# A change to a kernel

A Trainium2 kernel in Tile. Each change is traced through the code before it is run; then its result is given, and at the end why.

## The inputs

From the reference program:

~~~python
D_MODEL = 1024
BATCH = 1
SEQ = 1024
DEPTH = 2
GRID_W = 64
CTX_LEN = 256
NORM_EPS = 1e-6
ROPE_BASE = 10000.0
Q_BLOCK = 128
MLA_HEADS = 6
MLA_Q_RANK = 256
MLA_KV_RANK = 128
MLA_NOPE = 64
MLA_ROPE = 32
MLA_V = 64
MLA_WIDTH = MLA_HEADS * MLA_V
MLA_SCALE = (MLA_NOPE + MLA_ROPE) ** -0.5
SWA_HEADS = 6
SWA_KV_HEADS = 2
SWA_REP = SWA_HEADS // SWA_KV_HEADS
SWA_HEAD_DIM = 64
SWA_WINDOW = 128
SWA_WIDTH = SWA_HEADS * SWA_HEAD_DIM
SWA_SCALE = SWA_HEAD_DIM ** -0.5
CONV_CH = 256
CONV_K = 3
MIX_WIDTH = MLA_WIDTH + SWA_WIDTH + CONV_CH
IN_SPLITS = (MLA_Q_RANK, MLA_KV_RANK, MLA_ROPE, SWA_WIDTH, SWA_KV_HEADS * SWA_HEAD_DIM, SWA_KV_HEADS * SWA_HEAD_DIM, CONV_CH, CONV_CH, CONV_CH)
IN_WIDTH = sum(IN_SPLITS)
N_EXPERTS = 16
EXPERT_FF = 512
EC_CAPACITY_FACTOR = 2
N_MOD = 6
DEPTH_2 = 1
HEAD_DIM = 64
ROPE_THETA = 10000.0
F32 = jnp.float32
A_HEADS = 4
A_QK = HEAD_DIM
A_V = 2 * HEAD_DIM
A_QBLOCK = 128
B_HEADS = 4
B_DK = HEAD_DIM // 2
B_DV = HEAD_DIM
C_HEADS = 4
def setup_inputs(seed=0):
    out = dict(first_inputs(seed))
    for name, value in second_inputs(seed + 1).items():
        if name != "x":
            out[name + "_2"] = value
    return out
def setup_inputs(seed=0):
    import zlib
    import numpy as np
    out = dict(_drawn_inputs(seed))
    spreads = {}
    factors = {'norm1_g': 4.068,
     'mla_q_norm_g': 8.0,
     'mla_kv_norm_g': 8.0,
     'swa_sink': 8.0,
     'norm2_g': 4.836,
     'norm1_g_2': 7.752,
     'norm2_g_2': 4.635,
     'diff_lambda_2': 3.752,
     'diff_sub_g_2': 8.0,
     'gla_w_decay_2': 3.201,
     'gla_b_decay_2': 7.338,
     'gla_norm_g_2': 8.0,
     'na_rel_bias_2': 64.0,
     'b_router_group_2': 7.837,
     'b_router_expert_2': 8.0,
     'final_g_2': 8.946}
    for name, (base, spread) in spreads.items():
        noise = np.random.default_rng([zlib.crc32(name.encode()), seed]).standard_normal(out[name].shape)
        drawn = base * np.exp(spread * noise) if base else spread * noise
        out[name] = jnp.asarray(drawn.astype(out[name].dtype))
    for name, factor in factors.items():
        out[name] = (out[name] * factor).astype(out[name].dtype)
    return out
~~~

## The kernel

This version passes the check below. Parts that the changes do not touch are left out, as marked.

~~~python
import itertools
import math
from contextlib import ExitStack
import numpy as np
import concourse.bass as bass
import concourse.tile as tile
from concourse import mybir
from concourse.bass import ds
from concourse.masks import make_identity
F32 = mybir.dt.float32
F32R = mybir.dt.float32r
BF16 = mybir.dt.bfloat16
I32 = mybir.dt.int32
U32 = mybir.dt.uint32
AF = mybir.ActivationFunctionType
ALU = mybir.AluOpType
AX = mybir.AxisListType
PSUM = bass.MemoryType.PSUM
DRAM = bass.MemoryType.DRAM
P = 128
D = 1024
KD = D // P
# ... lines 23 to 27 left out
LT = NL // P
# ... lines 29 to 32 left out
CAP = 96
OVER = 21
LISTS = N_EXP2 + OVER
# ... lines 36 to 41 left out
def constants():
# ... lines 43 to 48 left out
    tok = np.concatenate([cos, cos, -sin, sin], -1)
# ... lines 50 to 74 left out
    oh = np.zeros((32, 64, 64))
    for d in range(31):
        oh[d] = (kc - qc) == d - 15
    start = np.clip(qc - 8, 0, 48)
    oh[31] = np.where((kc >= start) & (kc < start + 16), 0.0, MASKED)
# ... lines 80 to 92 left out
class Builder:
    def __init__(self, ctx, tc, I, C, out):
        self.ctx, self.tc, self.nc, self.I, self.C, self.out = ctx, tc, tc.nc, I, C, out
# ... lines 96 to 116 left out
    def pool(self, name, bufs=1, **kw):
# ... lines 118 to 140 left out
        V = self.nc.vector
# ... lines 142 to 153 left out
        for _ in range(3):
# ... lines 155 to 162 left out
    def columns(self, pool, psum, rows, name):
# ... lines 164 to 166 left out
        at = 0
# ... lines 168 to 190 left out
    def modulation(self, mod, ct, w, b, groups, raw, s, psum, tag="macc", hold=False):
# ... lines 192 to 209 left out
        acc, bias = [], []
# ... lines 211 to 235 left out
    def norm_all(self, order, src, rows, ht, s, raw, bank, cols, pre=None, ahead=False, given=None):
        nc = self.nc
        n = len(order)
        X, R, state = {}, {}, {}
# ... lines 240 to 269 left out
        def scales(i0):
            ss, w, two = R.pop((i0, "s"))
            r = self.rstd(s, ss[:, 0, :w], w, D, "n2" if two else "n", ss[:, 1, :w] if two else None)
            keep = s.tile([P, 2], F32, name="nr", bufs=3)
# ... lines 274 to 389 left out
    def feature_jobs(self, jobs, ht, s, ps, width=P, parts=1):
        todo = [(f, j) for f, js in jobs for j in js]
        raws, W = {}, {}
# ... lines 393 to 442 left out
        nc, I = self.nc, self.I
# ... lines 444 to 675 left out
        nc, I, d = self.nc, self.I, self.d1
# ... lines 677 to 707 left out
    def mla(self, li, full, mix, fill):
        nc, I, d = self.nc, self.I, self.d1
# ... lines 710 to 714 left out
        with self.pool("a1") as s, self.pool("a1p", space=PSUM) as ps:
# ... lines 716 to 718 left out
                return ps.tile([P, 512], F32, name="S", tag="S", bufs=4)
            fill = fill(s, bank) if fill else iter(())
            kh = [[s.tile([96, NT], F32R, name=f"kh{b}{i}") for i in range(2)] for b in range(2)]
            V = s.tile([P, TT, 6, P], F32R, name="V")
# ... lines 723 to 784 left out
            def scores(i):
                kind, h, t = U[i]
                sA = [sbank() for j in range(3 if kind == "L" else 2)]
                if kind == "L":
                    tk = slice(t * P, (t + 1) * P)
                    S = [(0, sA[0]), (512, sA[1]), (1024, sA[2][:, :256])]
# ... lines 791 to 801 left out
                else:
                    S = []
# ... lines 804 to 869 left out
            def push(i):
                kind, h, t = U[i]
                u = st[i]
                if kind == "C":
                    def run():
# ... lines 875 to 943 left out
        nc, I, d = self.nc, self.I, self.d1
# ... lines 945 to 995 left out
    def wo_prep(self, w_o, **side):
# ... lines 997 to 1000 left out
        def parts(pool, width=D, bufs=2, eng=None):
# ... lines 1002 to 1023 left out
    def swa(self, li, full, mix, xsrc):
        nc, I, d, a2 = self.nc, self.I, self.d1, self.a2t
# ... lines 1026 to 1029 left out
        with self.pool("a2") as s, self.pool("a2p", space=PSUM) as ps:
# ... lines 1031 to 1036 left out
            H = [(t, g, hh) for g in range(2) for t in q_tiles for hh in range(3)]
            st, un = {}, {}
            def scores(i):
# ... lines 1040 to 1044 left out
                S = ps.tile([P, 1024], F32, name="S", tag="S", bufs=2)
# ... lines 1046 to 1094 left out
            def sinks(i):
# ... lines 1096 to 1099 left out
                nc.scalar.activation(es, es, AF.Exp)
# ... lines 1101 to 1104 left out
            def tail(i):
# ... lines 1106 to 1114 left out
                nc.gpsimd.tensor_tensor(y, x[:, :, 0:64], v["r"].unsqueeze(2).to_broadcast([P, 3, 64]), op=ALU.mult)
                self.store(mixv[:, t, 384 + 192 * g:576 + 192 * g], y)
            n = len(H)
            extra = list(a2["later"])
# ... lines 1119 to 1155 left out
    def out_stage(self, tiles, mix_load, nt_major, group, xs, xd, h2d, router, handler, name="o", first=None, early=None, rush=True, ready=None):
# ... lines 1157 to 1162 left out
        with es:
            s = es.enter_context(self.pool(name + "s"))
            ps = es.enter_context(self.pool(name + "p", space=PSUM))
            G, X, M, MT, Y, H = {}, {}, {}, {}, {}, {}
            def bank():
                return ps.tile([P, 4, P], F32, name="tr", tag="tr", bufs=3)
            def fetch(i):
                t = tiles[i]
                x = s.tile([P, D], F32, name="x", bufs=4)
                M[i] = mix_load(s, t)
# ... lines 1173 to 1190 left out
            def mtr(i):
                m, cvt = M.pop(i)
# ... lines 1193 to 1259 left out
            if ready:
                X[0], M[0] = ready
# ... lines 1262 to 1305 left out
    def ec_route(self, dst):
        nc = self.nc
        def handler(s, lg, t, lt):
# ... lines 1309 to 1312 left out
            def b():
                nb = s.tile([P, 1], F32, name="ecnb", bufs=2)
                nc.vector.reduce_max(nb, v["l"], axis=AX.X, negate=True)
                e = v["e"] = s.tile([P, 16], F32, name="ece", bufs=2)
                den = s.tile([P, 1], F32, name="ecd", bufs=2)
                nc.scalar.activation(e, v["l"], AF.Exp, bias=nb, accum_out=den)
# ... lines 1319 to 1326 left out
    def topk_lat(self, aff, val, idx):
        nc = self.nc
        for r in range(16):
            c = slice(8 * r, 8 * r + 8)
            nc.vector.max(out=val[:, c], in_=aff)
            nc.vector.max_index(out=idx[:, c], in_max=val[:, c], in_values=aff)
            if r < 15:
                nc.vector.match_replace(out=aff, in_to_replace=val[:, c], in_values=aff, imm_value=-1.0)
            yield
    def topk_merge(self, s, val, idx, n, psum, keep):
# ... lines 1337 to 1340 left out
        tr = psum()
# ... lines 1342 to 1345 left out
        rev = psum()
        nc.tensor.matmul(rev[:, 0:32], lhsT=self.anti, rhs=both[:, :, 32:48], start=True, stop=True)
        ge = s.tile([P, 16], I32, name="tkg")
        nc.vector.tensor_tensor(ge, both[:, 0, 0:16], rev[:, 0:16], op=ALU.is_ge)
        vT = keep.tile([P, 16], F32, name="vT")
# ... lines 1351 to 1353 left out
        nc.vector.copy_predicated(pick, ge, both[:, 1, 0:16])
        iT = keep.tile([P, 16], I32, name="iT")
        nc.vector.tensor_copy(iT, pick)
        self.top = (vT, iT)
    def topk_ctx(self, aff, s, psum, keep):
        nc = self.nc
        val = s.tile([16, 32], F32, name="tcv")
        idx = s.tile([16, 32], U32, name="tci")
        for r in range(4):
            c = slice(8 * r, 8 * r + 8)
            nc.vector.max(out=val[:, c], in_=aff)
            nc.vector.max_index(out=idx[:, c], in_max=val[:, c], in_values=aff)
            if r < 3:
                nc.vector.match_replace(out=aff, in_to_replace=val[:, c], in_values=aff, imm_value=-1.0)
            yield
        both = s.tile([16, 2, 4, 32], F32, name="tcb")
        nc.vector.tensor_copy(both[:, 0], val.unsqueeze(1).to_broadcast([16, 4, 32]))
        nc.vector.tensor_copy(both[:, 1], idx.unsqueeze(1).to_broadcast([16, 4, 32]))
        tr = psum()
        nc.tensor.transpose(tr[:, 0:16], both[:, 0].rearrange("p a b -> p (a b)"), self.ident[:16, :16])
        nc.tensor.transpose(tr[:, 16:32], both[:, 1].rearrange("p a b -> p (a b)"), self.ident[:16, :16])
        vT = keep.tile([P, 16], F32, name="vTc")
# ... lines 1376 to 1378 left out
        gi = keep.tile([P, 4], I32, name="gic")
        for j in range(4):
            nc.vector.tensor_copy(gi[32 * j:32 * j + 32], rep[32 * j:32 * j + 32].rearrange("p (g j) -> p j g", j=4)[:, j, :])
        si = keep.tile([P, 16], I32, name="sic")
        nc.vector.tensor_scalar(si, rep, 4.0, self.quarter, op0=ALU.mult, op1=ALU.add)
        self.topc = (vT, gi, si)
        yield
    def gather(self, out, table, idx):
        self.got = self.nc.gpsimd.indirect_dma_start(out=out, out_offset=None, in_=table,
                                                     in_offset=bass.IndirectOffsetOnAxis(ap=idx, axis=0))
    def scatter_add(self, table, idx, in_):
        self.nc.gpsimd.indirect_dma_start(out=table, out_offset=bass.IndirectOffsetOnAxis(ap=idx, axis=0),
                                          in_=in_, in_offset=None, compute_op=ALU.add)
    def experts(self, s, ps, mats, idx, gate, xt, h2, gate_row, small=None):
        nc = self.nc
        n, m, order, R, fetch = mats.n, mats.m, mats.order, mats.R, mats.fetch
        W, XT, ACC, HID = {}, {}, {}, {}
        def split(j, half, eng=None):
# ... lines 1397 to 1405 left out
            eng.tensor_tensor(lo, r[:, c], hi.bitcast(F32), op=ALU.subtract)
            W[j, half] = (hi, lo)
# ... lines 1408 to 1428 left out
        def gu(e, kind, j, half):
            if half == 0:
                ACC[e, kind] = ps.tile([P, 512], F32, name="gu", tag="gu", bufs=3)[:m]
            acc, (hi, lo) = ACC[e, kind], W.pop((j, half))
# ... lines 1433 to 1450 left out
        def down(e, j, half):
            if half == 0:
                ACC[e] = [ps.tile([P, 512], F32, name="y", tag="y", bufs=2)[:m] for _ in range(2)]
            h, (hi, lo) = HID[e, "t"], W.pop((j, half))
# ... lines 1455 to 1460 left out
        def finish(e):
            yo = last.pop() if last else s.tile([m, D], F32, name="yo", bufs=2)
            for i in range(2):
                c = slice(512 * i, 512 * i + 512)
                nc.vector.scalar_tensor_tensor(yo[:, c], ACC[e][i], gate(e), gb[:m, c], op0=ALU.mult, op1=ALU.mult)
# ... lines 1466 to 1491 left out
        for j, (kind, e) in enumerate(order):
# ... lines 1493 to 1532 left out
    def block1_tail(self, li, xsrc, xl, xc, mod, mix, update_ctx, fill):
        nc, I = self.nc, self.I
        h2 = self.dram(f"h2_{li}", [NL, D])
        h2c = self.dram(f"h2c_{li}", [NC_, D]) if update_ctx else None
        lat = list(range(CT, TT))
        row = lambda r, i: self.mrow(mod, r, i)
        with self.pool("keep", side="right") as keep, self.pool("early", side="right") as early:
            aff = keep.tile([48, NL // 2], F32, name="aff")
            nc.gpsimd.memset(aff, -1.0)
            val = keep.tile([48, P], F32, name="tkv")
            idx = keep.tile([48, P], U32, name="tki")
            affc = keep.tile([16, NC_], F32, name="affc")
# ... lines 1545 to 1565 left out
            raws, at = [], iter(range(KD))
            def part_load():
                k = next(at, None)
# ... lines 1569 to 1574 left out
            for i, _ in enumerate(og):
# ... lines 1576 to 1583 left out
            with self.pool("mo") as s, self.pool("mop", space=PSUM) as ps:
# ... lines 1585 to 1589 left out
                run = self.experts(s, ps, mats, lambda e: self.top[1][:, e:e + 1], lambda e: self.top[0][:, e:e + 1], xl, h2, row(0, 5), small)
                bank = lambda: ps.tile([P, 4, P], F32, name="tr", tag="tr", bufs=2).rearrange("p a b -> p (a b)")
                done = itertools.count()
                def step():
# ... lines 1594 to 1601 left out
                    if k == 3:
                        next(run)
# ... lines 1604 to 1606 left out
                self.topk_merge(keep, val, idx, NL // 2, bank, keep)
                for _ in range(4):
                    step()
                next(run)
                if update_ctx:
                    for _ in self.topk_ctx(affc, keep, bank, keep):
# ... lines 1613 to 1615 left out
                next(run)
                self.mark("moe")
                for _ in run:
                    yield
    def project2(self, xsrc, mod, fill, after):
        nc, I = self.nc, self.I
        w_in = I["w_in_2"][0]
        ctx2 = I["ctx_2"][0]
        d = self.d2 = {"qa": self.dram("qa", [512, NT]), "ka": self.dram("ka", [512, NT]), "va": self.dram("va", [NT, 512]),
                       "qn": self.dram("qn", [256, NT]), "kn": self.dram("kn", [256, NT]), "vn": self.dram("vn", [NT, 256]),
                       "r": self.dram("rb", [NL, 256]), "mix": self.dram("mix2", [NL, D])}
        lat = list(range(CT, TT))
# ... lines 1628 to 1630 left out
        with es:
# ... lines 1632 to 1638 left out
            g = {"V": g_.tile([P, TT, 256], F32, name="V")}
# ... lines 1640 to 1644 left out
            def weights(c0, o0, n, room=raw):
# ... lines 1646 to 1648 left out
                return lambda eng: eng.tensor_tensor(lo, rv, hi.bitcast(F32), op=ALU.subtract)
# ... lines 1650 to 1663 left out
            for f, eng in zip(rest, (nc.vector, nc.gpsimd, nc.vector)):
# ... lines 1665 to 1667 left out
            for i, t in enumerate(order):
# ... lines 1669 to 1696 left out
            for f in (norm, fill):
                for _ in f:
                    pass
# ... lines 1700 to 1714 left out
            for i, _ in enumerate(feat):
# ... lines 1716 to 1751 left out
    def gla(self, g, gs, bank, psu):
        nc, I, C = self.nc, self.I, self.C
        V, k, q, gl = (g[n] for n in ("V", "k", "q", "gl"))
# ... lines 1755 to 1758 left out
        tri = s1.tile([P, 2, P], F32, name="tri")
        self.load(tri, C["tri"][:, 0:2, :])
# ... lines 1761 to 1764 left out
        self.load(wd[32:33, :], I["gla_b_decay_2"][0].rearrange("a n -> (a n)").unsqueeze(0))
        s = s1
        B = [s.tile([P, NT], F32, name=f"B{e}") for e in range(2)]
        S = [s.tile([P, LT, 64], F32, name=f"S{e}") for e in range(2)]
        t1 = ExitStack()
        z_ = t1.enter_context(self.pool("g2z", side="right"))
        yield
        for t0 in range(0, TT, 4):
# ... lines 1773 to 1783 left out
            nc.scalar.activation(az[:, :w], az[:, :w], AF.Exp, scale=-1.0)
# ... lines 1785 to 1787 left out
            nc.vector.tensor_tensor(zm[:, :w], zm[:, :w], az[:, :w], op=ALU.subtract)
            yield
            yield
            for e in range(2):
                acc = flat()
                for t in range(w):
                    nc.tensor.matmul(acc[:, t * P:(t + 1) * P], lhsT=zm[:, t, e * P:(e + 1) * P], rhs=tri[:, e, :], start=True, stop=True)
# ... lines 1795 to 1797 left out
        for e in range(2):
# ... lines 1799 to 1801 left out
            nc.scalar.activation(ee, end, AF.Exp)
            kt = z_.tile([P, TT, P], F32, name="kt", bufs=1)
            nc.gpsimd.tensor_tensor(kt, end.unsqueeze(2).to_broadcast([P, TT, P]), bv, op=ALU.subtract)
            yield
            nc.scalar.activation(kt, kt, AF.Exp)
# ... lines 1807 to 1816 left out
            order = list(range(TT)) if e == 0 else [1, 0] + list(range(TT - 1, CT - 1, -1))
            prev = None
            for i, t in enumerate(order[:-1]):
# ... lines 1820 to 1825 left out
                if i % 8 == 7 or i == TT - 2:
                    for j in range(i - i % 8, i + 1):
                        nxt = order[j + 1]
                        dst = S[e][:, nxt - CT, :] if nxt >= CT else z_.tile([P, 64], F32, name="sx", bufs=2)
# ... lines 1830 to 1837 left out
        t1.close()
# ... lines 1839 to 1847 left out
        H = LT // 2
        for c0 in (0, H):
            hl = slice(c0 * P, (c0 + H) * P)
            hk = slice(NC_ + c0 * P, NC_ + (c0 + H) * P)
            rt = s.tile([P, H, 256], F32, name="rt", bufs=1)
            self.load(rt, self.d2["r"][hl].rearrange("(t p) n -> p t n", p=P))
            A = s.tile([P, H, 4, P], F32, name="A", bufs=1)
            qx = []
            for e in range(2):
                x = s.tile([P, H * P], F32, name=f"qx{e}", bufs=1)
                nc.scalar.activation(x, B[e][:, hk], AF.Exp)
                nc.gpsimd.tensor_tensor(x, x, q[:, hl], op=ALU.mult)
                qx.append(x)
            rv = rt.rearrange("p t (h n) -> p (t h) n", n=64)
            nc.gpsimd.tensor_tensor(rv, rv, gg.unsqueeze(1).to_broadcast([P, 4 * H, 64]), op=ALU.mult)
# ... lines 1863 to 1871 left out
            yield from products(k[:, hk], q[:, hl], lambda a, acc: nc.vector.tensor_tensor(a, acc, d2.unsqueeze(1).to_broadcast([P, H, P]), op=ALU.mult))
            bf, bb = B[0][:, hk], B[1][:, hk]
            pend = None
            for li, b in enumerate(LEVELS):
                E = s.tile([P, 2, H * P], F32, name="E", bufs=2)
                def v(x):
                    return x.rearrange("p (g two n) -> p g two n", two=2, n=b)
                f, bk, eq, ek = v(bf), v(bb), v(E[:, 0]), v(E[:, 1])
                shape = [P, H * P // (2 * b), b]
                rf = f[:, :, 0, b - 1:b].to_broadcast(shape)
                rb = bk[:, :, 1, 0:1].to_broadcast(shape)
                nc.gpsimd.tensor_tensor(eq[:, :, 1, :], f[:, :, 1, :], rf, op=ALU.subtract)
                nc.gpsimd.tensor_tensor(eq[:, :, 0, :], bk[:, :, 0, :], rb, op=ALU.subtract)
                nc.vector.tensor_tensor(ek[:, :, 0, :], rf, f[:, :, 0, :], op=ALU.subtract)
                nc.vector.tensor_tensor(ek[:, :, 1, :], rb, bk[:, :, 1, :], op=ALU.subtract)
# ... lines 1887 to 1889 left out
                nc.scalar.activation(E, E, AF.Exp)
                nc.gpsimd.tensor_tensor(E[:, 0], E[:, 0], q[:, hl], op=ALU.mult)
                nc.vector.tensor_tensor(E[:, 1], E[:, 1], k[:, hk], op=ALU.mult)
                yield
                pend = products(E[:, 1], E[:, 0], lambda a, acc, li=li: nc.vector.copy_predicated(a, lm[:, li, :].unsqueeze(1).to_broadcast([P, H, P]), acc))
# ... lines 1895 to 1897 left out
            for h in range(4):
                hs = slice(32 * h, 32 * h + 32)
                u = flat()
                for c in range(H):
# ... lines 1902 to 1904 left out
                    for j in range(2):
                        nc.tensor.matmul(dst, lhsT=qx[j][hs, cs], rhs=S[j][hs, c0 + c, :], start=False, stop=j == 1, tile_position=(32 * h, 0))
# ... lines 1907 to 1913 left out
            nc.vector.reduce_sum(ss, sq.rearrange("p (h n) -> p h n", n=64), axis=AX.X)
# ... lines 1915 to 1917 left out
            nc.gpsimd.tensor_tensor(ov, ov, r.unsqueeze(2).to_broadcast([P, 4 * H, 64]), op=ALU.mult)
            nc.vector.tensor_tensor(o, o, rt, op=ALU.mult)
            self.store(self.d2["mix"][hl, 512:768].rearrange("(t p) n -> p t n", p=P), o)
# ... lines 1921 to 1925 left out
        nc, I = self.nc, self.I
# ... lines 1927 to 1947 left out
    def na_prep(self):
# ... lines 1949 to 1972 left out
        def split(h, kr, qr):
# ... lines 1974 to 1977 left out
            nc.gpsimd.tensor_tensor(K[1], kr, K[0].bitcast(F32), op=ALU.subtract)
            nc.gpsimd.tensor_tensor(Q[64:128], qr, Q[0:64].bitcast(F32), op=ALU.subtract)
        cur = loads(0)
        V = a["V"] = s.tile([P, TT, 256], F32, name="V")
# ... lines 1982 to 1991 left out
    def neighborhood(self, prep, fill):
# ... lines 1993 to 1995 left out
        with self.pool("nal", side="right") as s, self.pool("nap", space=PSUM) as ps:
# ... lines 1997 to 1999 left out
            def scores(i):
# ... lines 2001 to 2006 left out
                S = [ps.tile([P, 512], F32, name="S", tag="S", bufs=4) for _ in range(2)]
                K, Q = a["K"][h], a["Q"][h]
                for o, k0, w in ((S[0][:, 0:256], 0, 256), (S[0][:, 256:512], kb, 256), (S[1][:, :n - 256], kb + 256, n - 256)):
                    for j in range(2):
                        nc.tensor.matmul(o, lhsT=Q[:, tk], rhs=K[j][:, k0:k0 + w], start=j == 0, stop=j == 1)
                T = s.tile([P, 832], F32, name="T", bufs=4)
                nc.scalar.activation(T[:, 0:256], S[0][:, 0:256], AF.Copy, scale=0.125)
                nc.vector.scalar_tensor_tensor(T[:, 256:512], S[0][:, 256:512], 0.125, bm[:, 0:256], op0=ALU.mult, op1=ALU.add)
                nc.vector.scalar_tensor_tensor(T[:, 512:256 + n], S[1][:, :n - 256], 0.125, bm[:, 256:n], op0=ALU.mult, op1=ALU.add)
                nm = s.tile([P, 1], F32, name="nm", bufs=4)
                nc.vector.reduce_max(nm, T[:, :256 + n], axis=AX.X, negate=True)
                st[i] = dict(T=T, nm=nm, n=256 + n, r0=r0)
            def expo(i):
                u = st[i]
                l = s.tile([P, 1], F32, name="l", bufs=4)
                nc.scalar.activation(u["T"][:, :u["n"]], u["T"][:, :u["n"]], AF.Exp, bias=u["nm"], accum_out=l)
                u["l"] = l
            def trans(i):
                u = st[i]
                pt = u["pt"] = s.tile([P, 7, P], F32, name="pt", bufs=2)
                T = u["T"]
# ... lines 2028 to 2031 left out
                for b0, b1 in ((0, 4), (4, 6 + last)):
                    tr = ps.tile([P, 4, P], F32, name="tr", tag="tr", bufs=2)
                    for b in range(b0, b1):
                        w = min(P, u["n"] - b * P)
                        nc.tensor.transpose(tr[:w, b - b0, :], T[:, b * P:b * P + w], self.ident)
# ... lines 2037 to 2076 left out
    def diff_prep(self):
        nc, I, d = self.nc, self.I, self.d2
# ... lines 2079 to 2103 left out
            V = a["V"][h] = s.tile([P, TT, P], F32, name="V", bufs=2)
# ... lines 2105 to 2107 left out
        lam, pr = tmp[:, 0:256], tmp[:, 256:384].rearrange("p (a n) -> p a n", a=2)
# ... lines 2109 to 2116 left out
        nc.vector.tensor_tensor(pr, lv[:, :, 0, :], lv[:, :, 1, :], op=ALU.mult)
        ls = s.tile([P, 2], F32, name="ls")
        nc.vector.reduce_sum(ls, pr, axis=AX.X)
        nc.scalar.activation(ls, ls, AF.Exp)
        nlam = a["nlam"] = s.tile([P, 1], F32, name="nlam")
        nc.vector.tensor_tensor(nlam, ls[:, 1:2], ls[:, 0:1], op=ALU.subtract)
        nc.vector.tensor_scalar(nlam, nlam, -lam_init, None, op0=ALU.add)
        nc.vector.tensor_scalar(gs, gs, 1.0 - lam_init, None, op0=ALU.mult)
        for h in range(4):
# ... lines 2126 to 2131 left out
            nc.gpsimd.tensor_tensor(kl, x, kh.bitcast(F32), op=ALU.subtract)
            yield
            a["K"][h] = K = [[s.tile([P, NT], F32R, name=f"K{m}{i}", bufs=2) for i in range(2)] for m in range(2)]
            for m in range(2):
                for i, src in enumerate((kh, kl)):
# ... lines 2137 to 2141 left out
            for m in range(2):
                u, z = slice(64 * m, 64 * m + 64), slice(64 - 64 * m, 128 - 64 * m)
                nc.gpsimd.tensor_copy(Q[m][u], xq[u])
                nc.gpsimd.tensor_tensor(Q[m][z], xq[u], Q[m][u].bitcast(F32), op=ALU.subtract)
# ... lines 2146 to 2151 left out
    def diff_attention(self, prep, fill):
        nc, I = self.nc, self.I
        mix, a = self.d2["mix"], self.a4t
        with self.pool("dal") as s, self.pool("dap", space=PSUM) as ps:
# ... lines 2156 to 2159 left out
            def scores(i, m, mid=None):
# ... lines 2161 to 2163 left out
                S = [ps.tile([P, 512], F32, name="S", tag="S", bufs=5) for _ in range(3)]
                nm = s.tile([P, 3], F32, name=f"nm{m}", bufs=2)
                for c in range(3):
# ... lines 2167 to 2169 left out
                    for j in range(2):
                        nc.tensor.matmul(S[c][:, :w], lhsT=a["Q"][h][m][:, tk], rhs=a["K"][h][m][j][:, k0:k0 + w], start=j == 0, stop=j == 1)
                    nc.vector.reduce_max(nm[:, c:c + 1], S[c][:, :w], axis=AX.X, negate=True)
# ... lines 2173 to 2175 left out
                u[m] = (S, nb)
            def expo(i, m):
                u = st[i]
                S, nb = u[m]
                p = s.tile([P, NT], F32, name=f"p{m}", bufs=2)
                l = s.tile([P, 3], F32, name=f"l{m}", bufs=3)
                for c in range(3):
                    k0, w = 512 * c, 512 if c < 2 else 256
                    nc.scalar.activation(p[:, k0:k0 + w], S[c][:, :w], AF.Exp, bias=nb, scale=0.125, accum_out=l[:, c:c + 1])
                u[m] = (p, l)
            def combine(i):
# ... lines 2187 to 2189 left out
                nc.vector.reduce_sum(l[:, 0:1], l0, axis=AX.X)
                nc.vector.reduce_sum(l[:, 1:2], l1, axis=AX.X)
# ... lines 2192 to 2196 left out
            def trans(i, *parts):
                u = st[i]
                if 0 in parts:
                    u["pt"] = s.tile([P, TT, P], F32, name="pt", bufs=2)
                pt = u["pt"]
                for b0 in parts:
# ... lines 2203 to 2229 left out
            def norm(h, ts, r, w):
                os_ = O[h][0][:, ts]
                nc.gpsimd.tensor_tensor(os_, os_, r.unsqueeze(2).to_broadcast([P, w, P]), op=ALU.mult)
                nc.gpsimd.tensor_tensor(os_, os_, gs.unsqueeze(1).to_broadcast([P, w, P]), op=ALU.mult)
# ... lines 2234 to 2263 left out
                    expo(i + 1, 0)
                    scores(i + 1, 1, lambda: mid(i))
                else:
                    mid(i)
                if 0 <= i - 2 < n:
                    values(i - 2, 4, TT)
                if i + 1 < n:
                    expo(i + 1, 1)
                more(3, U[min(i + 1, n - 1)][0])
                next(fill, None)
                yield
            for f in late:
                f()
    def hier_steps(self, s, keep, LG, C_):
        nc = self.nc
        V = nc.vector
# ... lines 2280 to 2335 stand in the diff
            V.tensor_scalar(den, e2, 1.0, None, op0=ALU.add)
# ... lines 2337 to 2376 stand in the diff
        T = self.hier
        iota, tri, tok1 = C_["iota"], C_["tri"], C_["tok1"]
        pos, ex, oh = T["pos"], T["ex"], T["oh"]
        cn = psum()[:, :32]
        nc.tensor.matmul(cn, lhsT=tri[:, 3, :], rhs=T["cum"][:, LT], start=True, stop=True)
        yield
        cnt = s.tile([P, 32], F32, name="cnt")
        V.tensor_copy(cnt, cn)
        ob = s.tile([P, 33], F32, name="nov")
        V.memset(ob, 0.0)
        for j in range(1, -(-NL // CAP)):
            V.scalar_tensor_tensor(ob[:, 1:33], cnt, float(CAP) * j + 0.5, ob[:, 1:33], op0=ALU.is_gt, op1=ALU.add)
        yield
        for st in (1, 2, 4, 8, 16):
            nb = s.tile([P, 33], F32, name=f"ob{st}")
            V.tensor_copy(nb, ob)
# ... lines 2393 to 2398 left out
        pr = s.tile([P, LT, 32], F32, name="opr")
        for j in range(2):
            V.tensor_tensor(pr, oh[:, j], ob[:, 0:32].unsqueeze(1).to_broadcast([P, LT, 32]), op=ALU.mult)
            V.reduce_sum(bj, pr, axis=AX.X)
            V.tensor_tensor(bj, bj, ex[:, j], op=ALU.subtract)
            V.tensor_scalar(bj, bj, float(N_EXP2 - 1), None, op0=ALU.add)
            V.scalar_tensor_tensor(bj, pos[:, j], CAP - 0.5, bj, op0=ALU.is_gt, op1=ALU.mult)
            V.tensor_tensor(bj, bj, ex[:, j], op=ALU.add)
            V.scalar_tensor_tensor(bj, bj, float(CAP), pos[:, j], op0=ALU.mult, op1=ALU.add)
            V.tensor_copy(si[:, j], bj)
            V.tensor_scalar(pair[:, j, :, 0], tok1, -1.0, None, op0=ALU.add)
            V.tensor_copy(pair[:, j, :, 1], T["gate"][:, j])
            yield
        cmp = s.tile([P, OVER, 32], F32, name="cmp")
        V.tensor_tensor(cmp, ob[:, 1:33].unsqueeze(1).to_broadcast([P, OVER, 32]),
                        iota[:, 0:OVER].unsqueeze(2).to_broadcast([P, OVER, 32]), op=ALU.is_le)
        ov = s.tile([P, OVER], F32, name="ov")
        V.reduce_sum(ov, cmp, axis=AX.X)
        V.tensor_scalar(ov, ov, float(N_EXP2 - 1), None, op0=ALU.min)
        ove = self.ove = keep.tile([P, OVER + 1], I32, name="OVE")
# ... lines 2419 to 2421 left out
        for j in range(2):
            for t in range(LT):
                nc.gpsimd.indirect_dma_start(out=lists, out_offset=bass.IndirectOffsetOnAxis(ap=si[:, j, t:t + 1], axis=0),
                                             in_=pair[:, j, t, :], in_offset=None)
                for _ in range(3):
                    yield
    def block2_tail(self, xsrc, mod):
        nc, I, C = self.nc, self.I, self.C
        h2 = self.dram("h2b", [NL + P, D])
        x3 = self.x3 = self.dram("x3", [NL + P, D])
        lists = self.lists = self.dram("lists", [LISTS * CAP, 2])
        mix = self.d2["mix"]
        row = lambda i: self.mrow(mod, 0, i)
        keep = self.ctx.enter_context(self.pool("rk"))
        C_ = {n: keep.tile([P] + sh, F32, name="c" + n) for n, sh in (("iota", [P]), ("tri", [4, P]), ("tok1", [LT]), ("pad1", [1]))}
        up, down = I["w_expert_up_2"][0], I["w_expert_down_2"][0]
        mats = _Matrices(self, N_EXP2, CAP, lambda e: (up[e, :, 0:512], up[e, :, 512:1024], down[e]))
        mats.room(self.ctx.enter_context(self.pool("early")), 3)
# ... lines 2440 to 2463 stand in the diff
                self.load(rt[:, :, 4:36], I["w_router_expert_2"][0].rearrange("(k p) n -> p k n", p=P))
            def rows_in(s, t):
                m = s.tile([P, D], F32, name="m", bufs=2)
                self.load(m, mix[t * P:(t + 1) * P, :])
                return m, None
            rows = lambda x: (lambda t: x[t * P:(t + 1) * P, :])
            first = lambda t, x: nc.vector.scalar_tensor_tensor(x, x, self.rs2[:, t:t + 1], fg, op0=ALU.mult, op1=ALU.mult)
            og = self.out_stage(list(range(LT)), rows_in, 8,
                                lambda t: (0, row(2), row(4), row(3), I["norm2_g_2"][0]), lambda t: xsrc(t + CT), rows(x3), rows(h2),
                                (rt_load, 36), handler, "u", first, lambda: self.load(fg, self.bcast(I["final_norm_g"])))
            next(og)
            for n in C_:
                self.load(C_[n], C[n])
            init = hr.tile([CAP, OVER, 2], F32, name="init")
            self.load(init, C["list0"])
            self.store(lists[N_EXP2 * CAP:].rearrange("(b p) c -> p b c", p=CAP), init)
            zt = hr.tile([P, D], F32, name="zt")
            nc.gpsimd.memset(zt, 0.0)
            self.store(h2[NL:], zt)
            self.store(x3[NL:], zt)
            rb = keep.tile([P, 36], F32, name="rb")
            self.load(rb[:, 0:4], self.bcast(I["b_router_group_2"][0]))
            self.load(rb[:, 4:36], self.bcast(I["b_router_expert_2"][0]))
            for i, _ in enumerate(og):
                if i % 4 == 0:
                    next(run[0], None)
                    next(run[0], None)
                if i % 4 == 1 and i // 4 <= len(mats.slots):
                    with self.tc.issue_after(self.last.ins):
# ... lines 2493 to 2500 stand in the diff
            mats.room(s, 2)
            mats.fetch(len(mats.slots))
            bank = lambda: ps.tile([P, 4, P], F32, name="tr", tag="tr", bufs=2).rearrange("p a b -> p (a b)")
            over = self.hier_over(hv, keep, bank, lists, C_)
            for i, _ in enumerate(self.experts(s, ps, mats, lambda e: tok[:, e:e + 1], lambda e: gate[:, e:e + 1], x3, h2, row(5))):
                if i >= 4:
                    next(over, None)
                yield
    def overflow(self, mod):
        nc, I = self.nc, self.I
        ove = self.ove
        up, down = I["w_expert_up_2"][0], I["w_expert_down_2"][0]
        ov = self.lists[N_EXP2 * CAP:].rearrange("(b p) c -> b p c", p=CAP)
        nov = nc.values_load(ove[0:1, OVER:OVER + 1], min_val=0, max_val=OVER)
        with self.pool("of") as s, self.pool("ofp", space=PSUM) as ps, self.tc.For_i(0, nov, 1) as i:
            e = nc.values_load(ove[0:1, ds(i, 1)], engines=[mybir.EngineType.SP], min_val=0, max_val=N_EXP2 - 1)
            gb = s.tile([P, D], F32, name="gb")
            self.load(gb, self.bcast(self.mrow(mod, 0, 5)))
            rw = s.tile([CAP, 2], F32, name="rw")
            self.load(rw, ov[ds(i, 1)].rearrange("o p c -> (o p) c"))
            ti = s.tile([CAP, 1], I32, name="ti")
            nc.vector.tensor_copy(ti, rw[:, 0:1])
            xg = s.tile([CAP, D], F32, name="xg")
            self.gather(xg, self.dbg["h2b"], ti)
            def turn(src, n, name):
                pair = [s.tile([P, n, CAP], F32R, name=name + x) for x in "hl"]
                for b in range(0, n, 4):
                    tr = ps.tile([P, 4, P], F32, name="tr")
                    for q in range(4):
                        nc.tensor.transpose(tr[:, q, :CAP], src[:, (b + q) * P:(b + q + 1) * P], self.ident[:CAP, :CAP])
                    self.split(pair[0][:, b:b + 4], pair[1][:, b:b + 4], tr[:, :, :CAP])
                return pair
            def weights(w):
                k = w.shape[0] // P
# ... lines 2535 to 2538 left out
            def product(x, w, c, n, name):
                acc = ps.tile([P, 512], F32, name=name)[:CAP]
# ... lines 2541 to 2545 left out
            h = s.tile([CAP, 512], F32, name="h")
# ... lines 2547 to 2550 left out
            yo = s.tile([CAP, D], F32, name="yo")
            for m in range(2):
                c = slice(512 * m, 512 * m + 512)
                nc.vector.scalar_tensor_tensor(yo[:, c], product(hT, wd, c, 4, f"y{m}"), rw[:, 1:2], gb[:CAP, c], op0=ALU.mult, op1=ALU.mult)
            self.scatter_add(self.x3, ti, yo)
    def last_norm(self):
        nc = self.nc
        with self.pool("fn") as s:
            fg = s.tile([P, D], F32, name="fg")
            self.load(fg, self.bcast(self.I["final_g_2"]))
            X = [s.tile([P, D], F32, name=f"x{t}") for t in range(LT)]
# ... lines 2562 to 2577 left out
class _Tagged:
    def __init__(self, pool, n, tag=None):
        self.pool, self.n, self.tag = pool, n, tag
    def tile(self, shape, dtype, name=None, tag=None, **kw):
        return self.pool.tile(shape, dtype, name=name, tag=self.tag or tag, bufs=self.n)
class _Small:
    def __init__(self, b, s, ps, xc, h2c, gate, vT, gi, si):
        self.b, self.s, self.ps, self.xc, self.h2c, self.vT, self.gi, self.si = b, s, ps, xc, h2c, vT, gi, si
        self.gb = s.tile([P, 256], F32, name="gbc")
        for j in range(4):
            r = gate[256 * j:256 * j + 256]
            b.load(self.gb[32 * j:32 * j + 32], bass.AP(tensor=r.tensor, offset=r.offset, ap=[[0, 32]] + [list(x) for x in r.ap]))
        self.x, self.acc, self.hid = {}, {}, {}
        self.last = None
        self.fetch(0)
    def fetch(self, q):
        if q < 4:
            self.g = self.s.tile([P, D], F32, name="xgc", bufs=1)
            self.b.gather(self.g, self.h2c, self.gi[:, q:q + 1])
# ... lines 2597 to 2625 left out
        acc, x, w = self.acc[e], self.x[e // 4], raw.rearrange("p (k n) -> p k n", k=KD)
# ... lines 2627 to 2640 left out
        acc = self.ps.tile([P, 512], F32, name="y", tag="y", bufs=2)
# ... lines 2642 to 2651 left out
class _Matrices:
# ... lines 2653 to 2658 left out
        self.slots, self.R, self.next = [], {}, 0
    def room(self, pool, k):
        for _ in range(k):
            i = len(self.slots)
            self.slots.append(lambda i=i: pool.tile([P, 4096], F32, name=f"mraw{i}", bufs=1))
    def fetch(self, to):
        while self.next < min(to, len(self.order)):
            kind, e = self.order[self.next]
            w = self.weights(e)["GUD".index(kind)]
            r = self.R[self.next] = self.slots[self.next % len(self.slots)]()
            self.b.load(r.rearrange("p (k n) -> p k n", k=w.shape[0] // P), w.rearrange("(k p) n -> p k n", p=P))
            self.next += 1
def build(ctx, tc, I, C, out):
    E = mybir.EngineType
    with tc.manual_schedule(engines={E.PE, E.Activation, E.DVE, E.Pool}):
# ... lines 2674 to 2686 left out
        for li in range(2):
            full = li == 0
            b.mark(f"P{li}")
            for _ in b.project1(li, src, mods[li], full, modulate(0, [] if li else [0], hold=True), modulate(li, [1, 2])):
                pass
            b.mark(f"MLA{li}")
            for _ in b.mla(li, full, mix, b.na_table if li else None):
                pass
            b.mark(f"SWA{li}")
            for _ in b.swa(li, full, mix, src):
                pass
            b.mark(f"out{li}")
            for _ in b.block1_tail(li, src, xl[li], xc, mods[li], mix, full, b.modulation_part(*ada[li + 1], 0)):
                pass
# ... lines 2701 to 2705 left out
        pr = na()
        for _ in b.project2(src, mods[2], modulate(2, [1, 2]), pr):
            pass
# ... lines 2709 to 2716 left out
        for _ in b.neighborhood(pr, f):
            pass
        for _ in f:
            pass
        b.a3.close()
        b.mark("diff")
        for _ in b.diff_attention(dp, b.wo_prep(I["w_out_2"][0], side="right")):
            pass
        b.a4.close()
        b.mark("out2")
        for _ in b.block2_tail(src, mods[2]):
            pass
# ... lines 2729 to 2738 left out
def kernel(**inputs):
# ... lines 2740 to 2742 left out
    arrays, I, C = {}, {}, {}
    for name in _INS:
        a = np.ascontiguousarray(inputs[name])
        arrays["in_" + name] = a
        I[name] = nc.dram_tensor("in_" + name, a.shape, mybir.dt.from_np(a.dtype), kind="ExternalInput").ap()
    for name, a in constants().items():
        arrays["const_" + name] = a
        C[name] = nc.dram_tensor("const_" + name, a.shape, mybir.dt.from_np(a.dtype), kind="ExternalInput").ap()
# ... lines 2751 to 2755 left out
~~~

## The check

Each version is built for the chip and then run in the instruction-level simulator with its race detector on. The run must end, and the outputs must be finite and agree with the reference within bounds. A version can fail by a data race, a semaphore race, a deadlock, NaN or inf, wrong values, a read of memory that it has not written, or a refusal by the build. The simulator fills memory that was never written with NaN and refuses most reads of bytes that still belong to an earlier tile. Tile gives a tile its slot at its first write; tiles of one tag take their slots in the order in which the code first writes them, while other ready work may be reordered; a deadlock over slots is found when the kernel is built. The race detector takes semaphore waits and drains, with what follows from them, as order. Queue order serves between TensorE's matmuls and transposes, except in the row-tile case below; on another engine it does not order a compute instruction's write after an earlier compute instruction's read, whatever the distance. It also counts as data races, when nothing orders them, two engines on one PSUM bank and 32-partition quadrant, reads included; two matmuls from different row tiles of one tiling mode into one bank and quadrant; and two Pool instructions in which different Q7 cores both read or both write the same 16 partitions, the cores being counted from each operand's start partition. A wait on an engine's compute instruction covers its earlier compute instructions. Most reads of SBUF or PSUM bytes last written under another tensor's name are refused, padding included.

## Change 1, to the kernel above

~~~diff
--- before.py
+++ after.py
@@ -2280,56 +2280,56 @@
         iota, tri, tok1 = C_["iota"], C_["tri"], C_["tok1"]
         T = self.hier = {n: keep.tile([P] + sh, F32, name="h" + n) for n, sh in
                          (("pos", [2, LT]), ("gate", [2, LT]), ("ex", [2, LT]), ("oh", [2, LT, 32]), ("cum", [LT + 1, 32]))}
-        T["list"] = keep.tile([CAP, 64], F32, name="hlist")
         V.memset(T["cum"][:, 0], 0.0)
+        V.memset(LG[:, :, 4:8], -3e38)
         def batch(t0, t1):
             n = t1 - t0
             ts = slice(t0, t1)
             L = LG[:, ts]
-            def tl(shape, name):
-                return s.tile([P] + shape, F32, name=name)
-            def bc(a, m):
-                return a.unsqueeze(2).to_broadcast([P, n, m])
-            def io(m):
-                return iota[:, :m].unsqueeze(1).to_broadcast([P, n, m])
-            def first_max(x, m, name):
-                mx, ix, eq, oh = tl([n], name + "m"), tl([n], name + "x"), tl([n, m], name + "e"), tl([n, m], name + "o")
-                V.reduce_max(mx, x, axis=AX.X)
-                V.tensor_tensor(eq, x, bc(mx, m), op=ALU.is_equal)
-                V.scalar_tensor_tensor(eq, eq, -100.0, io(m), op0=ALU.mult, op1=ALU.add)
-                V.tensor_reduce(ix, eq, axis=AX.X, op=ALU.min)
-                V.tensor_scalar(ix, ix, 100.0, None, op0=ALU.add)
-                V.tensor_tensor(oh, io(m), bc(ix, m), op=ALU.is_equal)
-                return mx, ix, oh
-            g = L[:, :, 0:4]
-            gm, gi, goh = first_max(g, 4, "g")
-            yield
-            ge = tl([n, 4], "ge")
-            V.tensor_tensor(ge, g, bc(gm, 4), op=ALU.subtract)
-            nc.scalar.activation(ge, ge, AF.Exp)
-            le = L[:, :, 4:36].rearrange("p t (g e) -> p t g e", g=4)
+            def tl(shape, name, dt=F32):
+                return s.tile([P, LT // 2] + shape[1:], dt, name=name)[:, :n]
+            def io(m, *dims):
+                x = iota[:, :m]
+                for _ in dims:
+                    x = x.unsqueeze(1)
+                return x.to_broadcast([P, *dims, m])
+            def best(x, name):
+                v, i, f = tl([n, 8], name + "v"), tl([n, 8], name + "i", U32), tl([n, 2], name + "f")
+                for t in range(n):
+                    V.max(out=v[:, t], in_=x[:, t])
+                for t in range(n):
+                    V.max_index(out=i[:, t], in_max=v[:, t], in_values=x[:, t])
+                V.tensor_copy(f, i[:, :, 0:2])
+                return v, f
+            gv, gi = best(L[:, :, 0:8], "g")
+            goh = tl([n, 4], "go")
+            V.tensor_tensor(goh, io(4, n), gi[:, :, 0:1].to_broadcast([P, n, 4]), op=ALU.is_equal)
+            yield
+            le = L[:, :, 8:40].rearrange("p t (g e) -> p t g e", g=4)
             pk, sel = tl([n, 4, 8], "pk"), tl([n, 8], "sel")
             for t in range(n):
                 V.tensor_tensor(pk[:, t], le[:, t], goh[:, t].unsqueeze(2).to_broadcast([P, 4, 8]), op=ALU.mult)
-            yield
+            ge = tl([n, 4], "ge")
+            V.tensor_tensor(ge, L[:, :, 0:4], gv[:, :, 0:1].to_broadcast([P, n, 4]), op=ALU.subtract)
+            nc.scalar.activation(ge, ge, AF.Exp)
             V.tensor_reduce(sel, pk.rearrange("p t g e -> p t e g"), axis=AX.X, op=ALU.add)
-            v1, i1, oh1 = first_max(sel, 8, "a")
-            yield
-            V.scalar_tensor_tensor(sel, oh1, -1e38, sel, op0=ALU.mult, op1=ALU.add)
-            v2, i2, _ = first_max(sel, 8, "b")
+            yield
+            ev, ei = best(sel, "e")
             e2 = tl([n], "e2")
-            V.tensor_tensor(e2, v2, v1, op=ALU.subtract)
+            V.tensor_tensor(e2, ev[:, :, 1], ev[:, :, 0], op=ALU.subtract)
             nc.scalar.activation(e2, e2, AF.Exp)
             yield
             ex, oh, gate = T["ex"][:, :, ts], T["oh"][:, :, ts], T["gate"][:, :, ts]
-            for j, i in enumerate((i1, i2)):
-                V.scalar_tensor_tensor(ex[:, j], gi, 8.0, i, op0=ALU.mult, op1=ALU.add)
-                V.tensor_tensor(oh[:, j], io(32), bc(ex[:, j], 32), op=ALU.is_equal)
-            M = tl([n, 32], "M")
+            for j in range(2):
+                V.scalar_tensor_tensor(ex[:, j], gi[:, :, 0], 8.0, ei[:, :, j], op0=ALU.mult, op1=ALU.add)
+            for j in range(2):
+                V.tensor_tensor(oh[:, j], io(32, n), ex[:, j].unsqueeze(2).to_broadcast([P, n, 32]), op=ALU.is_equal)
+            M = s.tile([P, n, 32], F32, name=f"M{t0}")
             V.tensor_tensor(M, oh[:, 0], oh[:, 1], op=ALU.add)
             cum = T["cum"]
             for t in range(n):
                 V.tensor_tensor(cum[:, t0 + t + 1], cum[:, t0 + t], M[:, t], op=ALU.add)
+            T["M", t0] = M
             yield
             pg, den = tl([n], "pg"), tl([n], "den")
             V.reduce_sum(pg, ge, axis=AX.X)
@@ -2337,40 +2337,39 @@
             V.tensor_tensor(den, den, pg, op=ALU.mult)
             V.reciprocal(gate[:, 0], den)
             V.tensor_tensor(gate[:, 1], gate[:, 0], e2, op=ALU.mult)
-            T["M", t0] = M
-            yield
-        def lists(s, psum):
-            at, acc = psum()[:, :32 * LT].rearrange("p (t e) -> p t e", t=LT), psum()[:CAP, :64]
-            n = LT // 2
-            for t0 in (0, n):
-                nc.tensor.matmul(at[:, t0:t0 + n], lhsT=tri[:, 2, :], rhs=T["M", t0], start=True, stop=False)
-                nc.tensor.matmul(at[:, t0:t0 + n], lhsT=tri[:, 3, :], rhs=T["cum"][:, t0:t0 + n], start=False, stop=True)
-            W = s.tile([P, 2, LT, 2, 32], F32, name="W")
-            S = s.tile([P, 2, LT, CAP], F32, name="S")
-            pr = s.tile([P, LT, 32], F32, name="pr")
-            def bc(a, m):
-                return a.unsqueeze(2).to_broadcast([P, LT, m])
-            oh, pos = T["oh"], T["pos"]
+            yield
+        def lists(s, t0, t1, at, acc):
+            n = t1 - t0
+            nc.tensor.matmul(at, lhsT=tri[:, 2, :], rhs=T["M", t0], start=True, stop=False)
+            nc.tensor.matmul(at, lhsT=tri[:, 3, :], rhs=T["cum"][:, t0:t1], start=False, stop=True)
+            pr, S = s.tile([P, 2, n, 32], F32, name=f"pr{t0}"), s.tile([P, 2, n, CAP], F32, name=f"S{t0}")
+            W = s.tile([P, 2, n, 2, 32], F32, name=f"W{t0}")
+            oh, pos, gate = (T[x][:, :, t0:t1] for x in ("oh", "pos", "gate"))
             for j in range(2):
-                for c, x in ((0, tok1), (1, T["gate"][:, j])):
-                    nc.gpsimd.tensor_tensor(W[:, j, :, c], oh[:, j], bc(x, 32), op=ALU.mult)
+                for c, x in ((0, tok1[:, t0:t1]), (1, gate[:, j])):
+                    nc.gpsimd.tensor_tensor(W[:, j, :, c], oh[:, j], x.unsqueeze(2).to_broadcast([P, n, 32]), op=ALU.mult)
             for j in range(2):
-                V.tensor_tensor(pr, at, oh[:, j], op=ALU.mult)
-                V.reduce_sum(pos[:, j], pr, axis=AX.X)
-                V.tensor_tensor(S[:, j], iota[:, :CAP].unsqueeze(1).to_broadcast([P, LT, CAP]), bc(pos[:, j], CAP), op=ALU.is_equal)
-                for t in range(LT):
-                    nc.tensor.matmul(acc, lhsT=S[:, j, t], rhs=W[:, j, t].rearrange("p a e -> p (a e)"), start=j + t == 0, stop=j == 1 and t == LT - 1)
-            V.tensor_copy(T["list"], acc)
+                V.tensor_tensor(pr[:, j], at, oh[:, j], op=ALU.mult)
+            for j in range(2):
+                V.reduce_sum(pos[:, j], pr[:, j], axis=AX.X)
+            for j in range(2):
+                V.tensor_tensor(S[:, j], iota[:, :CAP].unsqueeze(1).to_broadcast([P, n, CAP]),
+                                pos[:, j].unsqueeze(2).to_broadcast([P, n, CAP]), op=ALU.is_equal)
+            for j in range(2):
+                for t in range(n):
+                    nc.tensor.matmul(acc, lhsT=S[:, j, t], rhs=W[:, j, t].rearrange("p a e -> p (a e)"),
+                                     start=t0 + j + t == 0, stop=j == 1 and t1 == LT and t == n - 1)
         return batch, lists
-    def hier_lists(self, keep, pad1):
+    def hier_lists(self, keep, acc, pad1):
         V = self.nc.vector
-        li = self.hier["list"]
         e = keep.tile([CAP, 32], F32, name="hempty")
-        V.tensor_scalar(e, li[:, 0:32], 0.0, pad1[:CAP], op0=ALU.is_equal, op1=ALU.mult)
-        V.scalar_tensor_tensor(e, li[:, 0:32], -1.0, e, op0=ALU.add, op1=ALU.add)
+        V.tensor_scalar(e, acc[:, 0:32], 0.0, pad1[:CAP], op0=ALU.is_equal, op1=ALU.mult)
+        V.scalar_tensor_tensor(e, acc[:, 0:32], -1.0, e, op0=ALU.add, op1=ALU.add)
         tok = keep.tile([CAP, 32], I32, name="htok")
         V.tensor_copy(tok, e)
-        return tok, li[:, 32:64]
+        gate = keep.tile([CAP, 32], F32, name="hlgate")
+        V.tensor_copy(gate, acc[:, 32:64])
+        return tok, gate
     def hier_over(self, s, keep, psum, lists, C_):
         nc = self.nc
         V = nc.vector
@@ -2440,24 +2439,23 @@
         with self.pool("hr", side="right") as hr:
             fg = hr.tile([P, D], F32, name="fg2")
             stack = self.stacked(36, keep)
-            LG = keep.tile([P, LT, 36], F32, name="LG")
+            LG = keep.tile([P, LT, 40], F32, name="LG")
             batch, make = self.hier_steps(hr, keep, LG, C_)
             run = [iter(())]
+            parts = [0, LT // 2, LT - 1, LT]
             def handler(s, lg, t, lt):
                 v = {}
                 def a():
                     v["l"] = lg()[:, :36]
                     nc.tensor.matmul(v["l"], lhsT=lt[:72], rhs=stack, start=True, stop=True)
                 def b():
-                    nc.vector.tensor_tensor(LG[:, t, :], v["l"], rb, op=ALU.add)
+                    nc.vector.tensor_tensor(LG[:, t, 0:4], v["l"][:, 0:4], rb[:, 0:4], op=ALU.add)
+                    nc.vector.tensor_tensor(LG[:, t, 8:40], v["l"][:, 4:36], rb[:, 4:36], op=ALU.add)
                 def c():
-                    if t == LT // 2 - 1:
-                        run[0] = batch(0, LT // 2)
-                    if t == LT - 1:
+                    if t + 1 in parts[1:]:
                         for _ in run[0]:
                             pass
-                        for _ in batch(LT // 2, LT):
-                            pass
+                        run[0] = batch(parts[parts.index(t + 1) - 1], t + 1)
                 return a, b, c
             def rt_load(rt):
                 self.load(rt[:, :, 0:4], I["w_router_group_2"][0].rearrange("(k p) n -> p k n", p=P))
@@ -2493,8 +2491,13 @@
                         mats.fetch(i // 4)
                 yield
             with self.pool("hl", side="right") as hl, self.pool("hp", space=PSUM) as hp:
-                make(hl, lambda: hp.tile([P, 512], F32, name="l", tag="l", bufs=2))
-            tok, gate = self.hier_lists(keep, C_["pad1"])
+                acc = hp.tile([CAP, 64], F32, name="lists")
+                for t0, t1 in zip(parts, parts[1:]):
+                    if t1 == LT:
+                        for _ in run[0]:
+                            pass
+                    make(hl, t0, t1, hp.tile([P, t1 - t0, 32], F32, name=f"at{t0}"), acc)
+                tok, gate = self.hier_lists(keep, acc, C_["pad1"])
         self.os.close()
         self.mark("moe")
         with self.pool("m2") as s, self.pool("m2p", space=PSUM) as ps, self.pool("ho", side="right") as hv:
~~~

### Trace

1. The hunks, in order.
- Hunk 1 (`hier_steps`, `batch`): drops SBUF tile `hlist`; adds `V.memset(LG[:, :, 4:8], -3e38)`; `tl` now makes `[P, LT // 2, ...]` tiles sliced `[:, :n]`; `first_max` is replaced by `best` (`V.max`, `V.max_index`, copy of U32 to F32); expert logits move to columns 8:40; `M` is named `M{t0}`.
- Hunk 2 (`lists`, `hier_lists`): `lists` runs once per part with PSUM tiles `at`, `acc` handed in; `pr`, `S`, `W` are named per `t0`; `hier_lists` reads `acc` from PSUM and copies gates into `hlgate`.
- Hunk 3 (`block2_tail`): `LG` grows to 40 columns; `parts = [0, LT // 2, LT - 1, LT]`; `b()` writes two slices; `c()` drains the previous batch and creates the next.
- Hunk 4: `acc` (tag `lists`) and `at0`, `at4`, `at7` in pool `hp`; three `make` calls; the last batch is drained before the third.

2. Constants. SEQ is 1024 and `LT = NL // P`; the passing `psum()[:, :32 * LT]` fits 512 columns. LT = 8 is taken, so `parts` = [0, 4, 7, 8], with n = 4, 3, 1, all within `LT // 2` = 4.

3. Who writes `LG` before `best` reads it? Columns 4:8 come from the memset for all t, columns 0:4 and 8:40 from `b()`. `best(L[:, :, 0:8], "g")` reads 0:8 and `le` reads 8:40, so all 40 columns have a writer. The memset is traced in `hier_steps`, before any batch. `ge` subtracts only on `L[:, :, 0:4]`, and `pk` multiplies only 8:40, so -3e38 meets no arithmetic and no inf can come from it.

4. Batch order. At t = 3, `t + 1` = 4 is in [4, 7, 8]; the empty iterator drains; index 1 gives `batch(0, 4)`. At t = 6, index 2 gives `batch(4, 7)` after `batch(0, 4)` is drained. At t = 7 `batch(4, 7)` is drained and `batch(7, 8)` is created. Each batch reads tiles up to t, whose `b()` precedes `c()` by name; the lines of `out_stage` that call them are left out. `cum[:, 4]` is written by the first batch at t = 3 and read by the second; `cum[:, 7]` is written at t0 + t + 1 = 4 + 2 + 1 and read by the third. The chain has no gap.

5. Does the last batch finish before it is read? It may advance in the `og` loop by `next(run[0], None)`; the remainder runs under `if t1 == LT`. `make` for (0, 4) needs `T["M", 0]`, `cum[:, 0:4]`; for (4, 7) `T["M", 4]`, `cum[:, 4:7]`; both batches were drained at t = 6 and t = 7. `T["M", 7]` is set before the third `make`, since the drain line comes first.

6. Slots in `hr`. Tags such as `gv`, `gi`, `gf`, `ge`, `e2` have one slot under the default `bufs=1` of `pool`. A new batch writes a tag only after the previous generator is fully traced, so every reader of the old tile lies earlier in program order. `M0`, `M4`, `M7` carry separate names and stay live until `make`. The late drain allocates in `hr` (side right) while `hl` is open on the same side; the tags except possibly `M7` already exist, and pool sizing lines are left out. No cycle over slots appears in the printed lines.

7. Partial tiles: is padding read? `tl` returns `[:, :n]`, and every read goes through that view: `v[:, t]`, `i[:, :, 0:2]`, `pk.rearrange(...)`, `gv[:, :, 0:1]`. For n = 3 and n = 1 rows n to 3 hold the earlier tile's bytes and no operand names them. `tl([n], "e2")` gives shape `[P, 4]` sliced to `[P, n]`.

8. `best` semantics. `V.max(out=v[:, t], in_=x[:, t])` takes 8 inputs and gives 8 outputs, the form `topk_lat` uses with `val[:, c]` of width 8 and a U32 index. `topk_merge` treats the result as sorted from the largest, so column 0 is the maximum and column 1 the second. For groups the four pads tie at -3e38, but only index columns 0:2 are copied, and both belong to the four real logits. `ex = gi * 8 + ei[j]`, `e2 = exp(v2 - v1)` is at most 1, and `pg` is at least 1: the same values as the removed code, and the reciprocal is finite.

9. VectorE neighbours. `max` then `max_index` on `v` is a same-engine read after write; the Trainium skill, VectorE: DVE Perf Modes, says such a pair needs a semaphore, and Tile emits waits from tile access history, as no critical section is used. All operands start at partition 0, so the quadrant hang needs no thought beyond that. `V.tensor_tensor(pr[:, j], at, oh[:, j])` has one PSUM input. `W` is written by GpSimd from SBUF operands only, all from partition 0.

10. PSUM groups. `hp` holds `lists`, `at0`, `at4`, `at7`: four live tiles, each padded to a bank, four of eight, against two before. Other PSUM pools open at that point are not printed; `og` is exhausted. The Trainium skill, PSUM — Partial Sum Buffer, says a `first_mm` clears the written bits of its whole bank. Does `at4`'s `start=True` clear the bits of the open `acc` group? The group spans all three calls, but `at4` and `at7` are live together with `acc` and so sit in other banks. `acc` has `start` only at t0 + j + t = 0, and `stop` only at j = 1, t1 = 8, t = 0 of the third call: 8 + 6 + 2 = 16 matmuls, the old 2 × LT. `at` widths are 128, 96 and 32 columns, each a start and a stop.

11. Two engines on one bank? `at{t0}` is written by TensorE and then read by VectorE only. `acc` is first read in `hier_lists`, after the last matmul. `V.tensor_scalar(e, acc[:, 0:32], 0.0, pad1[:CAP], ...)` has one PSUM tensor and an SBUF pointer scalar. `V.scalar_tensor_tensor(e, acc[:, 0:32], -1.0, e, ...)` has one PSUM input and one SBUF input. The call now sits inside the `with` of `hp`, so `acc` is still held. All 96 × 64 elements are written by the first matmul.

12. Values of `pos`. `at[:, t]` = tri2 · M[t] + tri3 · cum[t0 + t], the old formula per part. `pos[:, :, 0:4]`, `4:7`, `7:8` cover all LT for `hier_over`, and `cum[:, LT]` comes from the third batch. In `b()` the split `v["l"][:, 4:36]` to `LG[:, t, 8:40]` keeps the expert order, with `rb[:, 4:36]` matching.

13. SBUF. `hl` totals are S 2·8·96·4 = 6144 B, W 4096 B, as before; `pr` grows from 1024 to 2048 B. The growth is small.

14. Weighing. No printed line shows a fault. The riskiest new access is the `acc` group held open across the `start=True` matmuls of `at4` and `at7`, closed by `hp.tile([P, t1 - t0, 32], F32, name=f"at{t0}")`, which gives each its own bank. What remains is a build refusal over size-1 views or the late allocation in `hr`. The forecast is a pass.

Verdict before the run: it passes the check (chance of passing: 77 in 100).

### Result

The version passed the check.

## Why change 1 passed

A near version deadlocked:

~~~text
DeadlockException: Deadlock detected!
Tile mraw0_34275 (needed by I-34276, InstDMACopy from kernel.py::120) is waiting for a slot of tag 'mraw0' (without tag= or offset=, a tile's tag is its name) of pool 'early' (bufs=1); all of that tag's slots are held by mraw0_32990.
Tile mraw1_34277 (needed by I-34278, InstDMACopy from kernel.py::120) is waiting for a slot of tag 'mraw1' (without tag= or offset=, a tile's tag is its name) of pool 'early' (bufs=1); all of that tag's slots are held by mraw1_33130.
[cut]
~~~

From that version to this one:

~~~diff
--- before.py
+++ after.py
@@ -2295,10 +2295,10 @@
                 return x.to_broadcast([P, *dims, m])
             def best(x, name):
-                v, i, f = tl([n, 8], name + "v"), tl([n, 8], name + "i", U32), tl([n, 8], name + "f")
+                v, i, f = tl([n, 8], name + "v"), tl([n, 8], name + "i", U32), tl([n, 2], name + "f")
                 for t in range(n):
                     V.max(out=v[:, t], in_=x[:, t])
                 for t in range(n):
                     V.max_index(out=i[:, t], in_max=v[:, t], in_values=x[:, t])
-                V.tensor_copy(f, i)
+                V.tensor_copy(f, i[:, :, 0:2])
                 return v, f
             gv, gi = best(L[:, :, 0:8], "g")
@@ -2368,5 +2368,5 @@
         tok = keep.tile([CAP, 32], I32, name="htok")
         V.tensor_copy(tok, e)
-        gate = keep.tile([CAP, 32], F32, name="hgate")
+        gate = keep.tile([CAP, 32], F32, name="hlgate")
         V.tensor_copy(gate, acc[:, 32:64])
         return tok, gate
~~~

The version holds because every tile that the change adds has a tag of its own, or finds its tag released by readers traced earlier. The easiest place to break was pool `keep`. There `hier_steps` makes tiles with `name="h" + n`, one of them for `"gate"`, and so owns tag `hgate`. That tile is read late: `hier_over` has `V.tensor_copy(pair[:, j, :, 1], T["gate"][:, j])`, traced only from `i >= 4` of the `experts` loop.

The rule comes from the message: without `tag=` or `offset=`, a tile's tag is its name, and a tag of one slot is held until its holder is released. The near version named the list gates `hgate`. Its copy `V.tensor_copy(gate, acc[:, 32:64])` then needed the slot of `T["gate"]`, whose last reader comes later on the same engine, and the scalar `gate(e)` in `finish` needed that copy. The message is cut and does not name this pair. It names `mraw0_34275` and `mraw1_34277` waiting for slots held by `mraw0_32990` and `mraw1_33130`. These are likely downstream: the weight slots of `early` are freed only as `experts` advances, and its VectorE work stood behind the stalled copy. `name="hlgate"` gives the copy its own tag. The simulator pass settles nothing about the chip.

The trace in hindsight. The counts hold: parts 4, 3, 1; 8 + 6 + 2 = 16 matmuls; widths 128, 96, 32; S 6144 B, W 4096 B, `pr` 1024 to 2048 B. Steps 6 and 10 carried the forecast. The trace missed the closest risk: step 1 names `hlgate`, but step 6 examines only `hr` and never compares the new names in `keep` with `"h" + n`. Step 2 took LT = 8 without printed `NL`; steps 4, 6, 8 and 10 rested on left-out lines (`out_stage`, `pool`, `topk_merge`, other PSUM pools). The result settles the size-1 views and the late allocation in `hr`: both build.

To carry over. When a change adds a tile to a long-lived pool with one slot per tag, compare its name with every name in that pool, including names built from strings such as `"h" + n`. If one matches, check that the earlier tile's last reader is traced before the new tile's first write.
